# A change to a kernel

A Trainium2 kernel in raw Bass for eight cores. Each change is traced through the code before it is run; then its result is given, and at the end why.

## The inputs

From the reference program:

~~~python
D_MODEL = 1024
BATCH = 8
SEQ = 2048
DEPTH = 2
HEAD_DIM = 64
CONV_CH = D_MODEL // 4
LRU_WIDTH = D_MODEL // 4
LRU_HEADS = LRU_WIDTH // HEAD_DIM
ATT_WIDTH = D_MODEL // 2
ATT_HEADS = ATT_WIDTH // HEAD_DIM
D_MIX = CONV_CH + LRU_WIDTH + ATT_WIDTH
D_IN_PROJ = 2 * CONV_CH + 2 * LRU_WIDTH + 3 * ATT_WIDTH
IN_SPLITS = (CONV_CH, 2 * CONV_CH, 2 * CONV_CH + LRU_WIDTH, 2 * CONV_CH + 2 * LRU_WIDTH,
             2 * CONV_CH + 2 * LRU_WIDTH + ATT_WIDTH, 2 * CONV_CH + 2 * LRU_WIDTH + 2 * ATT_WIDTH)
CONV_KERNEL = 31
LRU_CONV_KERNEL = 4
LRU_C = 8.0
DILATED_PATTERNS = ((128, 1), (512, 4), (2048, 16))
ROPE_THETA = 10000.0
N_MEM = 256
MEM_HEADS = 4
MEM_HEAD_DIM = D_MODEL // MEM_HEADS
D_FF = 2816
FFN_CONV_KERNEL = 3
EPS = 1e-6
def setup_inputs(seed: int = 0) -> dict:
    key = jax.random.key(seed)
    ks = iter(jax.random.split(key, 40))
    L = DEPTH
    f32 = jnp.float32
    def nrm(shape, fan_in):
        return jax.random.normal(next(ks), shape, f32) * (fan_in ** -0.5)
    def gain(shape):
        return 1.0 + 0.05 * jax.random.normal(next(ks), shape, f32)
    def bias(shape):
        return 0.02 * jax.random.normal(next(ks), shape, f32)
    x = jax.random.normal(next(ks), (BATCH, SEQ, D_MODEL), f32)
    mem = jax.random.normal(next(ks), (BATCH, N_MEM, D_MODEL), f32)
    u = jax.random.uniform(next(ks), (L, LRU_WIDTH), f32, 0.9, 0.999)
    a0 = u ** (1.0 / LRU_C)
    lru_lambda = jnp.log(a0) - jnp.log1p(-a0)
    blk = LRU_WIDTH // LRU_HEADS
    return {
        "x": x,
        "mem": mem,
        "g_mix_pre": gain((L, D_MODEL)),
        "w_in": nrm((L, D_MODEL, D_IN_PROJ), D_MODEL),
        "conv_w": nrm((L, CONV_KERNEL, CONV_CH), CONV_KERNEL),
        "conv_b": bias((L, CONV_CH)),
        "conv_ln_g": gain((L, CONV_CH)),
        "conv_ln_b": bias((L, CONV_CH)),
        "lru_conv_w": nrm((L, LRU_CONV_KERNEL, LRU_WIDTH), LRU_CONV_KERNEL),
        "lru_conv_b": bias((L, LRU_WIDTH)),
        "lru_w_a": nrm((L, LRU_HEADS, blk, blk), blk),
        "lru_b_a": bias((L, LRU_WIDTH)),
        "lru_w_i": nrm((L, LRU_HEADS, blk, blk), blk),
        "lru_b_i": bias((L, LRU_WIDTH)),
        "lru_lambda": lru_lambda,
        "w_out": nrm((L, D_MIX, D_MODEL), D_MIX),
        "g_mix_post": gain((L, D_MODEL)),
        "g_mem_pre": gain((L, D_MODEL)),
        "g_mem_kv": gain((L, D_MODEL)),
        "w_mem_q": nrm((L, D_MODEL, D_MODEL), D_MODEL),
        "w_mem_kv": nrm((L, D_MODEL, 2 * D_MODEL), D_MODEL),
        "w_mem_o": nrm((L, D_MODEL, D_MODEL), D_MODEL),
        "g_mem_post": gain((L, D_MODEL)),
        "g_ffn_pre": gain((L, D_MODEL)),
        "w_up": nrm((L, D_MODEL, 2 * D_FF), D_MODEL),
        "ffn_conv_w": nrm((L, FFN_CONV_KERNEL, 2 * D_FF), FFN_CONV_KERNEL),
        "ffn_conv_b": bias((L, 2 * D_FF)),
        "w_down": nrm((L, D_FF, D_MODEL), D_FF),
        "g_ffn_post": gain((L, D_MODEL)),
    }
~~~

## The kernel

This version passes the check below. Parts that the changes do not touch are left out, as marked.

~~~python
import contextlib
import numpy as np
import concourse.bass as bass
import concourse.mybir as mybir
from concourse.bass_utils import run_bass_kernel_spmd
F32 = mybir.dt.float32
BF16 = mybir.dt.bfloat16
AF = mybir.ActivationFunctionType
ALU = mybir.AluOpType
S = 2048
D = 1024
NL = 2
TB = 512
# ... lines 14 to 17 left out
HT = 1024
# ... lines 19 to 23 left out
for _n, _w in [("g_mix_pre", 8), ("g_mix_post", 8), ("g_mem_pre", 8), ("g_mem_kv", 8), ("g_mem_post", 8),
               ("g_ffn_pre", 8), ("g_ffn_post", 8), ("conv_w", 64), ("conv_b", 2), ("conv_ln_g", 2),
               ("conv_ln_b", 2), ("lru_conv_w", 8), ("lru_conv_b", 2), ("lru_b_a", 2), ("lru_b_i", 2),
               ("lru_lambda", 2), ("ffn_conv_w", 132), ("ffn_conv_b", 44)]:
    PC[_n] = _o
# ... lines 29 to 35 stand in the diff
              "den", "pn", "am", "bm", "wk0", "wk1", "wk2", "wk3", "wq0", "wq1", "wo0", "wo1", "ug", "halo", "tap", "gelu", "fix", "g", "wd0", "wd1", "wd2", "out"]
def tbs(tb):
    return slice(tb * TB, (tb + 1) * TB)
def hts(h):
    return slice(h * HT, (h + 1) * HT)
class Book:
# ... lines 42 to 48 left out
    def hit(self, sem, *events, by=1):
        self.count[sem] += by
        for e in events:
            self.spot[e] = (sem, self.count[sem])
        return self.handles[sem], by
    def due(self, engine, *events):
        args = []
        for e in events:
            if self.past is None:
                continue
            sem, value = self.past.spot[e]
            if self.seen.get((engine, sem), 0) < value:
                self.seen[(engine, sem)] = value
                args.append((self.handles[sem], value))
        return args
    def open_tile(self, tile, banks=1, hold=False, at=None):
        b = self.next_bank if at is None else at
        while at is None and b % banks or any(b + i in self.held for i in range(banks)):
            b = (b + 1) % 8
        self.next_bank = (b + banks) % 8
        emptied = []
        for i in range(b, b + banks):
            if i in self.in_bank and ("emptied", self.in_bank[i]) not in emptied:
                emptied.append(("emptied", self.in_bank[i]))
            self.in_bank[i] = tile
            if hold:
                self.held[i] = tile
        self.bank_of[tile] = b
        return b, emptied
    def close_tile(self, tile):
        self.held = {b: t for b, t in self.held.items() if t != tile}
# ... lines 80 to 87 left out
    def slot(self, ring, key):
        return (self if self.past is None else self.past).slot_of.get((ring, key), 0)
class Weave:
# ... lines 91 to 99 left out
    def tick(self):
        for one in list(self.sides):
            if one[1] > 0:
                one[1] -= 1
            else:
                one[1] = one[2] - 1
                self.step(one)
# ... lines 107 to 109 left out
                self.step(one)
class Weights:
    def __init__(self):
# ... lines 113 to 119 stand in the diff
                self.order += [("up", l, h, gc, which) for gc in range(NGC) for which in range(2)]
        self.index = {w: n for n, w in enumerate(self.order)}
        self.asked = 0
    def slot(self, w):
        return self.index[w] % 4
def program(nc, bk, wts, dr, sb, psum):
    ps = [psum[:, b * TB:(b + 1) * TB] for b in range(8)]
    XH, HH, PAR, MSK, MEAN, IDENT, CST = (sb[n] for n in ("XH", "HH", "PAR", "MSK", "MEAN", "IDENT", "CST"))
# ... lines 128 to 134 stand in the diff
    G, WD, GT, UU, YFX, FIX = (sb[n] for n in ("G", "WD", "GT", "UU", "YFX", "FIX"))
    YFH = [HH[h].rearrange("p c t -> p (c t)").bitcast(F32).rearrange("p (c t) -> p c t", c=4) for h in range(2)]
    EPSAP, ONEAP = CST[:, 0:1], CST[:, 1:2]
    def par(l, name, i=0):
        c = PC[name] + i
        return PAR[:, l, c:c + 1]
# ... lines 141 to 154 left out
    def pe_stat_y(pe, nm):
        tile = ("norm", nm)
        b, emptied = bk.open_tile(tile, 2, hold=True)
        for c in range(8):
# ... lines 159 to 162 left out
            mm.then_inc(*bk.hit("full", ("sq_used", nm, c), *([("full", tile)] if c == 7 else [])))
            yield
        bk.close_tile(tile)
    def pe_stat_x(pe, nm):
        tile = ("norm", nm)
        b, emptied = bk.open_tile(tile, 2, hold=True)
        for c in range(8):
            for tq in range(2):
                for w in bk.due("pe", ("consts",), ("sq", nm, c, tq), *(emptied if c == 0 else [])):
                    pe.wait_ge(*w)
                pe.matmul(ps[b + tq], MEAN, SQX[:, bk.slot("sqx", (nm, c, tq)), :], start=c == 0, stop=c == 7).then_inc(
                    *bk.hit("full", ("sq_used", nm, c, tq), *([("full", tile)] if c == 7 and tq == 1 else [])))
            yield
        bk.close_tile(tile)
    def act_root(act, nm, width=HT):
        tile = ("norm", nm)
        b = bk.bank(tile)
        slot, prev = bk.take("rs", 2, nm)
        for w in bk.due("act", ("consts",), ("full", tile), *[("rs_used", key) for key in prev]):
            act.wait_ge(*w)
        act.activation(out=RS[:, slot, 0:width], in_=psum[:, b * TB:b * TB + width], func=AF.Ln, bias=EPSAP, scale=1.0).then_inc(
            *bk.hit("rs", ("rs_ln", nm), ("emptied", tile)))
        for w in bk.due("act", ("rs_ln", nm)):
            act.wait_ge(*w)
        act.activation(out=RS[:, slot, 0:width], in_=RS[:, slot, 0:width], func=AF.Exp, scale=-0.5).then_inc(
            *bk.hit("rs", ("rs", nm)))
    def act_root_side(act, nm):
        act_root(act, nm)
        yield
    def act_pre(act, nm):
        l, kind, h = nm
# ... lines 194 to 201 stand in the diff
                    *bk.hit("sq", ("sq", nm, c, tq)))
# ... lines 203 to 220 stand in the diff
        return [("full", ("cs", l, h, 3, 1))] if kind == "ffn_pre" else []
    def dve_pre(dve, nm):
        l, kind, h = nm
        for c in range(8):
            for w in bk.due("dve", ("rs", nm), x_made(nm, c), *h_free(nm)):
                dve.wait_ge(*w)
            dve.scalar_tensor_tensor(out=HH[h][:, c, :], in0=XH[h][:, c, :], scalar=par(l, "g_" + kind, c),
                                     in1=RS[:, bk.slot("rs", nm), :], op0=ALU.mult, op1=ALU.mult).then_inc(
                *bk.hit("h", ("h", l, kind, c, h), *([("rs_used", nm)] if c == 7 else [])))
            yield
    def dve_post(dve, nm, src):
        l, kind, h = nm
        def scale(c):
            for w in bk.due("dve", ("rs", nm), ("y", l, kind, h, c)):
                dve.wait_ge(*w)
            dve.scalar_tensor_tensor(out=src(h, c), in0=src(h, c), scalar=par(l, "g_" + kind, c), in1=RS[:, bk.slot("rs", nm), :],
                                     op0=ALU.mult, op1=ALU.mult).then_inc(
                *bk.hit("ynorm", ("ynorm", nm, c), *([("rs_used", nm)] if c == 7 else [])))
        scale(0)
        for c in range(8):
# ... lines 241 to 244 left out
            dve.tensor_tensor(out=XH[h][:, c, :], in0=XH[h][:, c, :], in1=src(h, c), op=ALU.add).then_inc(
                *bk.hit("x", ("x", nm, c), ("y_used", l, kind, h, c)))
            yield
    def run(side):
        for _ in side:
            pass
# ... lines 251 to 253 left out
    def by(side, n):
# ... lines 255 to 258 left out
        b, emptied = bk.open_tile(tile)
        s = wts.slot(w)
        for kc in range(8):
# ... lines 262 to 264 left out
        mm.then_inc(*bk.hit("full", ("full", tile), *([("w_used", w)] if used else [])))
    def pe_half(pe, tile, w, rhs, events):
        b, emptied = bk.open_tile(tile, 2)
        s = wts.slot(w)
        for tq in range(2):
# ... lines 270 to 273 left out
        mm.then_inc(*bk.hit("full", ("full", tile), ("w_used", w)))
# ... lines 275 to 281 left out
    def pool_feed(pool, last):
        while wts.asked <= min(last, len(wts.order) - 1):
            n = wts.asked
            w = wts.order[n]
            for x in bk.due("pool", *([("w_used", wts.order[n - 4])] if n >= 4 else [])):
                pool.wait_ge(*x)
            pool.dma_start(out=WS[:, n % 4, :, :], in_=w_source(w)).then_inc(*bk.hit("ws%d" % (n % 4), ("w", w), by=16))
            wts.asked += 1
# ... lines 290 to 295 stand in the diff
            pe_half(pe, ("y", l, kind, h, oc), (wname, l, h, oc), lambda kc, tq: src(kc)[:, tbs(2 * h + tq)], lambda kc: mixed_made(l, h, kc))
            weave.tick()
    def act_y(act, l, kind, h, oc, dst, before):
        tile = ("y", l, kind, h, oc)
        nm = (l, kind, h)
        slot, prev = bk.take("sqy", 2, (nm, oc))
        for w in bk.due("act", ("full", tile), *[("sq_used", *key) for key in prev]):
            act.wait_ge(*w)
        act.activation(out=SQY[:, slot, :], in_=pair(bk.bank(tile)), func=AF.Square).then_inc(*bk.hit("sq", ("sq", nm, oc)))
# ... lines 305 to 307 left out
    def act_proj_out(act, weave, l, kind, h, free):
        for oc in range(8):
            act_y(act, l, kind, h, oc, yt, free(oc))
            weave.tick()
# ... lines 312 to 328 stand in the diff
            if h and i == 2:
                pe_gates(pe, l, 1)
        for ch in range(2):
# ... lines 332 to 337 left out
    def pe_tiles(pe, l, h, some):
        for name, ch, w in some:
            for tq in range(2):
                tb = 2 * h + tq
                pe_proj(pe, (name, l, ch, tb), ("in", l, h, w), h_rhs(tb), h_events(l, "mix_pre", tb), used=tq == 1)
    def pe_v(pe, l, blk):
        tile = ("v", l, blk)
        h, i = blk // 8, blk % 8
        b, emptied = bk.open_tile(tile)
        for kc in range(8):
            for w in bk.due("pe", *((("wv", l), *emptied) if kc == 0 else ()), ("h", l, "mix_pre", kc, h)):
                pe.wait_ge(*w)
            mm = pe.matmul(ps[b], HH[h][:, kc, 128 * i:128 * i + 128], WV[:, kc, :], start=kc == 0, stop=kc == 7)
# ... lines 351 to 357 stand in the diff
        for i in range(8):
            if i % 4 == 0:
                act_b(act, l, h, i // 4)
# ... lines 361 to 364 left out
            blk = 8 * h + i
# ... lines 366 to 368 left out
            act.copy(out=VS[:, blk % 2, :, :].rearrange("p a c -> p (a c)"), in_=ps[bk.bank(tile)]).then_inc(
# ... lines 370 to 379 left out
            act.dma_start(out=dr["vd"][:, 128 * blk:128 * blk + 128, :].rearrange("a t c -> t a c"), in_=VS[:, blk % 2, :, :]).then_inc(
                *bk.hit("vd%d" % (blk % 2), ("v_out", l, blk), by=16))
        for ch in range(2):
            for tq in range(2):
                tb = 2 * h + tq
                tile = ("a_gate", l, ch, tb)
                before = [("glu", l, *glu_at(4 * h + 2 * ch + tq - 2))] if 4 * h + 2 * ch + tq >= 2 else []
                for w in bk.due("act", ("full", tile), *stored(l, 0), *before):
                    act.wait_ge(*w)
                act.activation(out=SGT[:, tq, :], in_=ps[bk.bank(tile)], func=AF.Sigmoid).then_inc(
# ... lines 390 to 392 left out
    def act_b(act, l, h, ch):
        for tq in range(2):
            tb = 2 * h + tq
            tile = ("b_x", l, ch, tb)
            for w in bk.due("act", ("full", tile), *stored(l, 0)):
                act.wait_ge(*w)
            act.copy(out=BX[:, ch, 4 + tb * TB:4 + (tb + 1) * TB], in_=ps[bk.bank(tile)]).then_inc(
                *bk.hit("bx", ("bx", l, ch, tb), ("emptied", tile)))
        for tq in range(2):
            tb = 2 * h + tq
            tile = ("b_gate", l, ch, tb)
            for w in bk.due("act", ("full", tile)):
                act.wait_ge(*w)
            act.activation(out=BG[:, ch, tbs(tb)], in_=ps[bk.bank(tile)], func=AF.Gelu_apprx_tanh).then_inc(
                *bk.hit("bg", ("bg", l, ch, tb), ("emptied", tile)))
    def glu_at(n):
        return (n % 4) // 2, 2 * (n // 4) + n % 2
    def stored(l, h):
# ... lines 411 to 424 stand in the diff
                weave.tick()
                if h:
                    dve_lru(dve, l, 2 * i + qk)
# ... lines 428 to 430 left out
        if h == 0:
# ... lines 432 to 434 left out
            dve.memset(UPB[:, :, 0:32], 0.0).then_inc(*bk.hit("glu", ("upad", l)))
            dve.memset(BX[:, :, 0:4], 0.0).then_inc(*bk.hit("glu", ("bpad", l)))
        for ch in range(2):
            for tq in range(2):
# ... lines 439 to 442 left out
                dve.tensor_tensor(out=UPB[:, ch, 32 + tb * TB:32 + (tb + 1) * TB], in0=ps[bk.bank(tile)], in1=SGT[:, tq, :],
                                  op=ALU.mult).then_inc(*bk.hit("glu", ("glu", l, ch, tb), ("emptied", tile)))
# ... lines 445 to 465 left out
    def dve_taps(dve, l):
# ... lines 467 to 469 left out
        for ch in range(2):
            c0 = PC["conv_w"] + 32 * ch
            taps = PAR[:, l, c0:c0 + 32].unsqueeze(2).to_broadcast([128, 32, 32])
            eye = EYE.unsqueeze(1).to_broadcast([128, 32, 32])
            dve.tensor_tensor(out=TAPS[ch].rearrange("p c a j -> p (c a) j"), in0=eye, in1=taps, op=ALU.mult).then_inc(
                *bk.hit("diag", ("diag", l, ch)))
    def rotation(h, g, tq, qk):
        n = 4 * (2 * g + tq) // 2 + qk
# ... lines 478 to 483 stand in the diff
        for i, (ab, cs) in enumerate(((0, 0), (1, 1), (0, 1), (1, 0))):
            tile = ("rope", l, g, tb, qk, ab)
            for w in bk.due("dve", ("full", tile), ("csn", l, tb), *([("rot", l, h, n - 1, i // 2)] if n else [])):
                dve.wait_ge(*w)
# ... lines 488 to 503 stand in the diff
        for a in range(4):
            pool.dma_start(out=GW[:, a, :], in_=dr["gw"][l, a]).then_inc(*bk.hit("gw", ("gw", l), by=16))
        pool_feed(pool, wts.index[("in", l, 1, 4)])
        for w in bk.due("pool", ("sq_used", (l, "mix_pre", 1), 7, 1)):
            pool.wait_ge(*w)
        pool.dma_start(out=MSK.rearrange("p a t -> p (a t)"), in_=dr["msk"]).then_inc(*bk.hit("masks", ("masks", l), by=16))
        pool_feed(pool, wts.index[("in", l, 1, 9)])
        pool_ub(pool, l, 0)
        pool_feed(pool, wts.index[("in", l, 1, 11)])
        pool_a2(pool, l, 0)
        pool_feed(pool, wts.index[("in", l, 1, 15)])
        pool_ub(pool, l, 1)
        pool_feed(pool, wts.index[("in", l, 1, 1)])
# ... lines 517 to 524 stand in the diff
            else:
                before = [("y_used", l - 1, "ffn_post", 0, 7)] if l else []
            for w in bk.due("sp", *before):
                sp.wait_ge(*w)
# ... lines 529 to 535 stand in the diff
                    *bk.hit("xin4", *[("x_in", 1, i) for i in range(4)], by=16))
        if h:
            for n in range(3):
                sp_taps(sp, l, n)
        for i, (g, tq) in enumerate(GROUPS):
            for qk in range(2):
                n, slot = rotation(h, g, tq, qk)
                for w in bk.due("sp", ("rot", l, h, n, 0), ("rot", l, h, n, 1)):
                    sp.wait_ge(*w)
                for hd in range(4):
# ... lines 546 to 552 stand in the diff
    def sp_store_x(sp, l, h, c):
        for w in bk.due("sp", ("x", (l - 1, "ffn_post", h), c)):
            sp.wait_ge(*w)
        sp.dma_start(out=dr["xd"][h, c], in_=XH[h][:, c, :]).then_inc(*bk.hit("xst%d" % h, ("x_stored", l, h), by=16))
# ... lines 557 to 561 left out
    def unit_parts(u):
# ... lines 563 to 565 left out
        if pat == 0:
            i0 = 4 * m + 2 * i
            blk = [slice(128 * n, 128 * n + 128) for n in range(i0 - 1, i0 + 2)]
# ... lines 569 to 596 left out
        b, emptied = bk.open_tile(tile, 2, at=2 * (t % 2))
# ... lines 598 to 607 left out
        mm.then_inc(*bk.hit("full", ("full", tile)))
# ... lines 609 to 646 left out
        mm.then_inc(*bk.hit("full", ("pv_done", l, u), *([("full", tile), ("full", sums)] if t in LAST else []),
                            *([("v_used", l, p, pat)] if m == 3 and i == 1 else [])))
    def pe_beside(pe, l, t):
        for tb in range(NTB):
# ... lines 651 to 677 left out
            mm.then_inc(*bk.hit("full", ("full", tile)))
    def pe_ln(pe, l, tb, kind):
        tile = (kind, l, tb)
        b, emptied = bk.open_tile(tile, at=7)
# ... lines 682 to 685 left out
        mm.then_inc(*bk.hit("full", ("full", tile)))
# ... lines 687 to 697 left out
            mm.then_inc(*bk.hit("full", ("full", tile), *([("lru_full", l, it)] if a else [])))
    def pe_gate(pe, l, it, n):
        ch, hf = it_at(it)
        a, tq = n // 2, n % 2
        tile = ("lru", l, it, n)
        b, emptied = bk.open_tile(tile, at=6)
        for w in bk.due("pe", *emptied, ("gw", l), ("ub", l, it)):
            pe.wait_ge(*w)
        pe.matmul(ps[6], GW[:, 2 * a + ch, :], UBS[hf][:, tbs(tq)], start=True, stop=True).then_inc(
            *bk.hit("full", ("full", tile), *([("lru_full", l, it)] if n == 3 else [])))
    def act_mix(act, l):
        for t in range(NU + 8):
            if t < NU:
# ... lines 711 to 713 left out
                dst, before = p_tile(l, u)
# ... lines 715 to 721 left out
    def act_den(act, l, p, m):
# ... lines 723 to 726 left out
        act.activation(out=R2[:, n % 2, :], in_=ps[5], func=AF.Ln, scale=float(D)).then_inc(*bk.hit("rinv", ("r_ln", l, p, m), ("emptied", tile)))
# ... lines 728 to 731 left out
        for tb in range(NTB):
# ... lines 733 to 762 left out
    def act_conv(act, l, tb, ch):
# ... lines 764 to 766 left out
        act.activation(out=AC[tb % 2][:, ch, :], in_=ps[6 + ch], func=AF.Identity, bias=par(l, "conv_b", ch), scale=1.0).then_inc(
            *bk.hit("conv", ("conv", l, ch, tb), ("emptied", tile)))
    def act_ln_log(act, l, tb):
        tile = ("norm", l, tb)
        for w in bk.due("act", ("full", tile), *([("scaled", l, 1, tb - 2)] if tb >= 2 else [])):
            act.wait_ge(*w)
        act.activation(out=RS[:, tb % 2, 0:TB], in_=ps[7], func=AF.Ln, bias=EPSAP, scale=D / 256.0).then_inc(
            *bk.hit("rs", ("ln_ln", l, tb), ("emptied", tile)))
    def act_ln_root(act, l, tb):
        for w in bk.due("act", ("ln_ln", l, tb)):
            act.wait_ge(*w)
        act.activation(out=RS[:, tb % 2, 0:TB], in_=RS[:, tb % 2, 0:TB], func=AF.Exp, scale=-0.5).then_inc(*bk.hit("rs", ("ln_rs", l, tb)))
    def act_silu_e(act, l, tb, ch):
        for w in bk.due("act", ("scaled", l, ch, tb), ("lam", l), *([("cat", l, ch, tb - 1)] if tb else [])):
            act.wait_ge(*w)
        act.activation(out=RS[:, ch, TB:HT], in_=AC[tb % 2][:, ch, :], func=AF.Exp, bias=CST[:, 14 + ch:15 + ch], scale=CST[:, 12 + ch:13 + ch]).then_inc(
# ... lines 783 to 793 left out
    def act_lambda(act, l):
        for w in bk.due("act", ("par",), ("consts",)):
            act.wait_ge(*w)
        act.activation(out=CST[:, 4:6], in_=PAR[:, l, PC["lru_lambda"]:PC["lru_lambda"] + 2], func=AF.Exp, scale=-1.0).then_inc(
            *bk.hit("lam", ("lam_e", l)))
        for w in bk.due("act", ("lam_e", l)):
            act.wait_ge(*w)
        act.activation(out=CST[:, 4:6], in_=CST[:, 4:6], func=AF.Ln, bias=ONEAP, scale=1.0).then_inc(*bk.hit("lam", ("lam_l", l)))
    def act_gates(act, l, it):
# ... lines 803 to 809 stand in the diff
        act_gate_ln(act, l, it, 0)
        act_gate_exp(act, l, it)
        act_decay(act, l, it)
        act_gate_ln(act, l, it, 1)
    def act_gate(act, l, it, n):
        ch, hf = it_at(it)
        a, tq = n // 2, n % 2
# ... lines 817 to 819 left out
        act.activation(out=(T1S, T3S)[a][hf][:, tbs(tq)], in_=ps[6], func=AF.Exp, bias=CST[:, 8 + 2 * a + ch:9 + 2 * a + ch], scale=-1.0).then_inc(
# ... lines 821 to 846 left out
    def pool_ub(pool, l, it):
        before = [("lru_full", l, it - 1)] if it % 2 else [("full", ("norm", (l - 1, "ffn_post", 1)))] if it == 0 and l else []
# ... lines 849 to 851 left out
    def pool_a2(pool, l, it):
# ... lines 853 to 855 left out
        pool.tensor_tensor(out=T1S[hf], in0=T2S[hf], in1=T2S[hf], op=ALU.mult).then_inc(*bk.hit("a2", ("a2", l, it)))
    def pool_mix(pool, l):
        for t in range(NU + 8):
            for tb in range(NTB):
# ... lines 860 to 862 left out
                if k in (9, 17):
# ... lines 864 to 866 left out
                    pool.tensor_copy(out=SQ[:, ch, :], in_=AC[tb % 2][:, ch, :]).then_inc(*bk.hit("sqp", ("mean_in", l, ch, tb)))
                if k == 17 + 2 * tb and tb % 2 == 0:
                    pool_a2(pool, l, 2 + tb // 2)
                if k == 20:
                    for ch in range(2):
# ... lines 872 to 874 left out
                        pool.tensor_tensor(out=SQ[:, 2 + ch, :], in0=a, in1=a, op=ALU.mult).then_inc(*bk.hit("sqp", ("norm_in", l, ch, tb)))
    def dve_mix(dve, l):
        for t in range(NU + 8):
            if 1 <= t <= NU:
                dve_mask(dve, l, t - 1)
            if t - LAG in LAST:
# ... lines 881 to 885 left out
                dve.tensor_copy(out=OS[:, n % 2, :], in_=ps[4]).then_inc(
                    *bk.hit("o_out", ("o_out", l, p, m), ("emptied", tile)))
            if t - LAG - 1 in LAST:
# ... lines 889 to 892 left out
                dve.tensor_tensor(out=QT[:, p, tbs(m)], in0=OS[:, n % 2, :], in1=R2[:, n % 2, :], op=ALU.mult).then_inc(
# ... lines 894 to 903 left out
    def dve_lambda(dve, l):
# ... lines 905 to 909 left out
        dve.tensor_scalar(out=CST[:, 4:6], in0=CST[:, 4:6], scalar1=-8.0, scalar2=None, op0=ALU.mult, op1=ALU.bypass).then_inc(
            *bk.hit("lamv", ("lam", l)))
    def dve_beside(dve, l, t):
        for tb in range(NTB):
# ... lines 914 to 920 left out
            if k in (25, 26):
# ... lines 922 to 924 left out
                dve.tensor_tensor(out=AC[tb % 2][:, ch, :], in0=AC[tb % 2][:, ch, :], in1=RS[:, tb % 2, 0:TB], op=ALU.mult).then_inc(
                    *bk.hit("ln", ("scaled", l, ch, tb)))
            if k in (29, 30):
# ... lines 928 to 930 left out
                dve.tensor_scalar(out=AC[tb % 2][:, ch, :], in0=AC[tb % 2][:, ch, :], scalar1=par(l, "conv_ln_g", ch),
                                  scalar2=par(l, "conv_ln_b", ch), op0=ALU.mult, op1=ALU.add).then_inc(*bk.hit("ln", ("z", l, ch, tb)))
            if k in (31, 32):
# ... lines 934 to 936 left out
                dve.tensor_tensor(out=CA[:, ch, tbs(tb)], in0=AC[tb % 2][:, ch, :], in1=RS[:, ch, TB:HT], op=ALU.mult).then_inc(
# ... lines 938 to 940 left out
        for tb in range(NTB):
# ... lines 942 to 944 left out
    def dve_tap(dve, l, it, j):
# ... lines 946 to 948 left out
        if j == 0:
            if it % 2:
                before = [("ub", l, it - 1), ("biu", l, it - 1)]
            elif hf:
                before = [*stored(l, 1), *moved(l, 1)]
            else:
                before = [("y_used", l - 1, "ffn_post", 1, 7)] if l else []
            for w in bk.due("dve", ("bpad", l), *[("bx", l, ch, tb) for tb in range(2 * hf + 2)], *before):
                dve.wait_ge(*w)
            dve.tensor_scalar(out=u, in0=src, scalar1=par(l, "lru_conv_w", 4 * ch), scalar2=par(l, "lru_conv_b", ch),
                              op0=ALU.mult, op1=ALU.add).then_inc(*bk.hit("u", ("u", l, it, 0)))
        else:
            for w in bk.due("dve", ("u", l, it, j - 1)):
                dve.wait_ge(*w)
            dve.scalar_tensor_tensor(out=u, in0=src, scalar=par(l, "lru_conv_w", 4 * ch + j), in1=u, op0=ALU.mult, op1=ALU.add).then_inc(
                *bk.hit("u", ("u", l, it, j)))
    def dve_recur(dve, l, it, n):
# ... lines 966 to 968 left out
        if n == 0:
            for w in bk.due("dve", ("b_ln", l, it), ("gate_l", l, it, 1)):
                dve.wait_ge(*w)
            dve.scalar_tensor_tensor(out=t3, in0=t1, scalar=0.5, in1=t3, op0=ALU.mult, op1=ALU.subtract).then_inc(*bk.hit("lru", ("share_ln", l, it)))
# ... lines 973 to 997 left out
        for h, c, before in ([(0, c, [("u", l, 3, 3), *[("x4", l, n) for n in (5, 6, 7)]]) for c in range(6)] + [(0, 6, [("cat", l, 1, 2)])] + [(1, c, [("lru_out", l, 3)]) for c in range(4)]
                             + [(0, 7, [("full", ("conv", l, 1, 3))])] + [(1, c, [("full", ("conv", l, 1, 3))]) for c in range(4, 8)]):
# ... lines 1000 to 1003 left out
    def sp_taps(sp, l, n):
        tb, ch = n // 2, n % 2
        before = [("full", ("conv", l, ch_, tb_)) for tb_, ch_ in [((n - 3) // 2, (n - 3) % 2)] if n >= 3]
# ... lines 1007 to 1014 left out
    def sp_values(sp, l, n):
        p, pat = n // 3, (2, 0, 1)[n % 3]
        slot, prev = bk.take("vr", 5, (p, pat)) if l == 0 else (bk.slot("vr", (p, pat)), [((n - 5) // 3, (2, 0, 1)[(n - 5) % 3])] if n >= 5 else [])
        before = [("v_used", l, *key) for key in prev]
# ... lines 1019 to 1032 left out
        sp.dma_start(out=dst.rearrange("p (m r) c -> p m r c", m=4) if pat == 1 else dst, in_=src).then_inc(
            *bk.hit("vr%d" % slot, ("v_in", l, p, pat), by=16))
    def pe_kv_stat(pe, l):
        nm = (l, "kv", 0)
        b, emptied = bk.open_tile(("norm", nm), hold=True)
# ... lines 1038 to 1044 left out
                    bk.close_tile(("norm", nm))
# ... lines 1046 to 1054 left out
        b, emptied = bk.open_tile(tile)
# ... lines 1056 to 1061 left out
        mm.then_inc(*bk.hit("full", ("full", tile)))
    def pe_a(pe, l, hd, d):
        tile = ("am", l, hd, d)
        b, emptied = bk.open_tile(tile, 2)
# ... lines 1066 to 1071 left out
        mm.then_inc(*bk.hit("full", ("full", tile), *([("w_used", ("mq", l, j)) for j in (2 * hd, 2 * hd + 1)] if d else [])))
    def pe_b(pe, l, hd, kt):
        tile = ("bm", l, 2 * hd + kt)
        b, emptied = bk.open_tile(tile, 2)
# ... lines 1076 to 1081 left out
        mm.then_inc(*bk.hit("full", ("full", tile), *([("w_used", ("mo", l, j)) for j in (2 * hd, 2 * hd + 1)] if kt else [])))
# ... lines 1083 to 1092 left out
            mm.then_inc(*bk.hit("full", ("full", tile)))
# ... lines 1094 to 1096 left out
        b, emptied = bk.open_tile(tile, 2)
# ... lines 1098 to 1102 left out
        mm.then_inc(*bk.hit("full", ("full", tile)))
    def pe_s(pe, weave, l, h):
        for hd in range(4):
# ... lines 1106 to 1109 left out
        for tq in range(2):
# ... lines 1111 to 1140 left out
    def act_kv_norm(act, l):
        nm = (l, "kv", 0)
        for c in range(8):
            slot, prev = bk.take("sqx", 4, (nm, c))
# ... lines 1145 to 1158 left out
            *bk.hit(name, (name, l, i), ("emptied", tile)))
# ... lines 1160 to 1171 left out
        for hd in range(4):
# ... lines 1173 to 1192 left out
        nm = (l, "kv", 0)
# ... lines 1194 to 1253 left out
            mm.then_inc(*bk.hit("full", ("wd_used", l, n), *([("full", tile)] if part else [])))
# ... lines 1255 to 1324 left out
    def pool_wd(pool, l, n):
        oc, part = DOWN[n % len(DOWN)]
        if n == 0:
            before = [("full", ("y", l, "mem_post", 1, 7))]
        else:
            before = [("wd_used", l, n - 3)] if n >= 3 else []
# ... lines 1331 to 1334 left out
    def pool_product(pool, l, h, gc):
        before = []
        if gc == 0:
            before = [("full", ("y", l, "ffn_post", 0, 7))] if h else []
# ... lines 1339 to 1355 left out
    with nc.Block() as block:
# ... lines 1357 to 1457 left out
        def _(dve):
# ... lines 1459 to 1463 left out
            dve.memset(MEAN, 1.0 / D).then_inc(*bk.hit("consts", ("consts",)))
# ... lines 1465 to 1502 left out
                for h in range(2):
                    pool_ffn(pool, l, h)
        @block.sync
# ... lines 1506 to 1514 stand in the diff
                for h in range(2):
                    sp_project(sp, l, h)
                sp_mix(sp, l)
            for h in range(2):
                for c in range(8):
                    for w in bk.due("sp", ("x", (NL - 1, "ffn_post", h), c)):
                        sp.wait_ge(*w)
                    sp.dma_start(out=dr["outT"][c * 128:(c + 1) * 128, hts(h)], in_=XH[h][:, c, :]).then_inc(*bk.hit("out", ("out",), by=16))
            sp.wait_ge(bk.handles["out"], 16 * 16)
def sbuf_map(nc):
    base = -(-nc.sbuf_base // 64) * 64
    t = {}
# ... lines 1527 to 1532 stand in the diff
    xb = put("XA", [128, 8, HT], F32, xa)
    ha = put("XB", [128, 8, HT], F32, xb)
    o = put("HA", [128, 8, HT], BF16, ha)
    o = put("HB", [128, 8, HT], BF16, o)
    t["XH"], t["HH"] = [t["XA"], t["XB"]], [t["HA"], t["HB"]]
# ... lines 1538 to 1573 left out
    o = put("RT", [128, 4, TB], F32, o)
    o = put("VS", [128, 2, 4, 128], BF16, o)
    o = put("IDENT", [128, 128], BF16, o)
    o = put("GW", [128, 4, 128], BF16, o)
# ... lines 1578 to 1583 stand in the diff
    o = put("R2", [128, 2, TB], F32, o)
    o = put("AC1", [128, 2, TB], F32, o + 2 * TB * 4)
    put("EYE", [128, 32], BF16, z + 86272)
    t["AC"] = [t["AC0"], t["AC1"]]
# ... lines 1588 to 1607 left out
def build_once(past):
    nc = bass.Bass("TRN2", target_bir_lowering=False)
    dr = {}
    for name, shape in (("xT", [D, S]), ("memT", [D, NMEM]), ("par", [NL, 128, NPAR]), ("w_in", [NL, W_IN_EXT // 128, 128, 8, 128]),
# ... lines 1612 to 1615 left out
        dr[name] = nc.dram_tensor(name, shape, F32, kind="ExternalInput").ap()
    dr["vd"] = nc.dram_tensor("vd", [4, S, 128], BF16).ap()
    dr["xd"] = nc.dram_tensor("xd", [2, 8, 128, HT], F32).ap()
    dr["outT"] = nc.dram_tensor("outT", [D, S], F32, kind="ExternalOutput").ap()
    with contextlib.ExitStack() as es:
        sb = sbuf_map(nc)
        psum = es.enter_context(nc.psum_tensor("psum", [128, 8 * TB], F32))
        handles = {s: es.enter_context(nc.semaphore("s_" + s)) for s in SEMAPHORES}
        bk = Book(handles, past)
# ... lines 1625 to 1644 left out
def _prep_shared(inp):
# ... lines 1646 to 1655 left out
    par = np.zeros((NL, 128, NPAR), np.float32)
# ... lines 1657 to 1683 left out
        "par": par, "w_in": tile_w(w_in_ext), "gw": gw, "w_out": tile_w(f(inp["w_out"])), "w_mq": np.ascontiguousarray(f(inp["w_mem_q"]).transpose(0, 2, 1)).reshape(NL, 8, 128, 8, 128),
# ... lines 1685 to 1702 left out
~~~

## The check

Each version is built for the chip and then run in the instruction-level simulator with its race detector on. The run must end, and the outputs must be finite and agree with the reference within bounds. A version can fail by a data race, a semaphore race, a deadlock, NaN or inf, wrong values, a read of memory that it has not written, or a refusal by the build. The simulator fills memory that was never written with NaN and refuses most reads of bytes that still belong to an earlier tile. The race detector takes semaphore waits and drains, with what follows from them, as order. Queue order serves between TensorE's matmuls and transposes, except in the row-tile case below; on another engine it does not order a compute instruction's write after an earlier compute instruction's read, whatever the distance. It also counts as data races, when nothing orders them, two engines on one PSUM bank and 32-partition quadrant, reads included; two matmuls from different row tiles of one tiling mode into one bank and quadrant; and two Pool instructions in which different Q7 cores both read or both write the same 16 partitions, the cores being counted from each operand's start partition. A wait on an engine's compute instruction covers its earlier compute instructions. Most reads of SBUF or PSUM bytes last written under another tensor's name are refused, padding included.

## Change 1, to the kernel above

~~~diff
--- before.py
+++ after.py
@@ -29,7 +29,7 @@
     _o += _w
 NPAR = -(-_o // 8) * 8
 W_IN_EXT = 2560
-SEMAPHORES = ["setup_sp", "setup_pool", "masks", "xin0", "xin1", "xin2", "xin3", "xin4", "sqv", "xst0", "xst1", "xre0", "xre1", "consts", "full", "sq", "rs", "h", "x",
+SEMAPHORES = ["setup_sp", "setup_pool", "masks", "xin0", "xin1", "xin2", "xin3", "xin4", "xin5", "xin6", "xin7", "xin8", "sqv", "xst0", "xst1", "xre0", "xre1", "consts", "full", "sq", "rs", "h", "x",
               "y", "ynorm", "ws0", "ws1", "ws2", "ws3", "wv", "gw", "csn0", "csn1", "rope", "rot", "mv0", "mv1", "mv2", "mv3", "xf0", "xf1", "xf2", "vs", "vd0", "vd1",
               "vr0", "vr1", "vr2", "vr3", "vr4", "pexp", "pmask", "o_out", "rinv", "attn", "diag", "glu_s", "glu", "conv", "ln", "silu",
               "bx", "bg", "lam", "lamv", "u", "ub", "gate", "decay", "beta", "a2", "sqp", "lru", "memx", "memn", "km", "vm", "pm",
@@ -113,7 +113,8 @@
         self.order = []
         for l in range(NL):
             for h in range(2):
-                self.order += [("in", l, h, i) for i in (4, 6, 8, 9, 10, 11, 5, 7, 12, 13, 14, 15, 2, 0, 3, 1)]
+                start = (8, 9, 10, 11, 4, 6) if l == 0 and h == 0 else (4, 6, 8, 9, 10, 11)
+                self.order += [("in", l, h, i) for i in start + (5, 7, 12, 13, 14, 15, 2, 0, 3, 1)]
             self.order += [("out", l, h, oc) for h in range(2) for oc in range(8)]
             self.order += [("mq", l, j) for j in range(4)] + [("mo", l, j) for j in range(4)]
             for h in range(2):
@@ -128,7 +129,7 @@
     SQY, SQX, RS, WS = (sb[n] for n in ("SQY", "SQX", "RS", "WS"))
     WV, VS, GW, CSN, RT, QT, KT, VR, PP, P2, OS, R2, CA = (
         sb[n] for n in ("WV", "VS", "GW", "CSN", "RT", "QT", "KT", "VR", "PP", "P2", "OS", "R2", "CA"))
-    UPB, STG, X4, TAPS, EYE, SGT, AC, BG, BX = (sb[n] for n in ("UPB", "STG", "X4", "TAPS", "EYE", "SGT", "AC", "BG", "BX"))
+    UPB, STGF, STG, X4, TAPS, EYE, SGT, AC, BG, BX = (sb[n] for n in ("UPB", "STGF", "STG", "X4", "TAPS", "EYE", "SGT", "AC", "BG", "BX"))
     UBS, US, T1S, T2S, T3S = (sb[n] for n in ("UBS", "US", "T1S", "T2S", "T3S"))
     SQ = SQY.rearrange("p a t -> p (a t)").rearrange("p (a t) -> p a t", a=4)
     MT, MN, KM, VM, AM, BM, PM, DN, WK, WQ, WO = (sb[n] for n in ("MT", "MN", "KM", "VM", "AM", "BM", "PM", "DN", "WK", "WQ", "WO"))
@@ -194,8 +195,6 @@
         for c in range(8):
             for tq in range(2):
                 slot, prev = bk.take("sqx", 4, (nm, c, tq))
-                if nm == FIRST and tq:
-                    continue
                 for w in bk.due("act", x_made(nm, c), *[("sq_used", *key) for key in prev]):
                     act.wait_ge(*w)
                 act.activation(out=SQX[:, slot, :], in_=XH[h][:, c, tbs(tq)], func=AF.Square).then_inc(
@@ -203,18 +202,43 @@
             yield
         act_root(act, nm)
         yield
-    FIRST = (0, "mix_pre", 0)
-    def dve_first(dve):
+    FIRSTQ = [(0, "mix_pre", 0, tq) for tq in range(2)]
+    def pe_first_stat(pe, tq):
+        nm = FIRSTQ[tq]
+        tile = ("norm", nm)
+        b, emptied = bk.open_tile(tile, hold=True)
         for c in range(8):
-            for w in bk.due("dve", x_made(FIRST, c), *([("sq_used", FIRST, c - 2, 1)] if c >= 2 else [])):
-                dve.wait_ge(*w)
-            x = XH[0][:, c, tbs(1)]
-            dve.tensor_tensor(out=SQX[:, bk.slot("sqx", (FIRST, c, 1)), :], in0=x, in1=x, op=ALU.mult).then_inc(
-                *bk.hit("sqv", ("sq", FIRST, c, 1)))
+            for w in bk.due("pe", ("consts",), ("sq", nm, c), *(emptied if c == 0 else [])):
+                pe.wait_ge(*w)
+            pe.matmul(ps[b], MEAN, SQX[:, 2 * tq + c % 2, :], start=c == 0, stop=c == 7).then_inc(
+                *bk.hit("full", ("sq_used", nm, c), *([("full", tile)] if c == 7 else [])))
+        bk.close_tile(tile)
+    def act_first(act, tq):
+        nm = FIRSTQ[tq]
+        for c in range(0, 8, 2):
+            for w in bk.due("act", ("x_in", 0, tq, c // 2), *([("sq_used", nm, c - 2)] if c else [])):
+                act.wait_ge(*w)
+            act.activation(out=SQX[:, 2 * tq, :], in_=XH[0][:, c, tbs(tq)], func=AF.Square).then_inc(*bk.hit("sq", ("sq", nm, c)))
+        act_root(act, nm, TB)
+    def dve_first(dve, tq):
+        nm = FIRSTQ[tq]
+        for c in range(1, 8, 2):
+            for w in bk.due("dve", ("x_in", 0, tq, c // 2), *([("sq_used", nm, c - 2)] if c > 1 else [])):
+                dve.wait_ge(*w)
+            x = XH[0][:, c, tbs(tq)]
+            dve.tensor_tensor(out=SQX[:, 2 * tq + 1, :], in0=x, in1=x, op=ALU.mult).then_inc(*bk.hit("sqv", ("sq", nm, c)))
+    def dve_first_pre(dve, tq):
+        nm = FIRSTQ[tq]
+        for c in range(8):
+            for w in bk.due("dve", ("rs", nm), ("x_in", 0, tq, c // 2)):
+                dve.wait_ge(*w)
+            dve.scalar_tensor_tensor(out=HH[0][:, c, tbs(tq)], in0=XH[0][:, c, tbs(tq)], scalar=par(0, "g_mix_pre", c),
+                                     in1=RS[:, bk.slot("rs", nm), 0:TB], op0=ALU.mult, op1=ALU.mult).then_inc(
+                *bk.hit("h", ("hq", c, tq), *([("h", 0, "mix_pre", c, 0)] if tq else []), *([("rs_used", nm)] if c == 7 else [])))
     def x_made(nm, c):
         l, kind, h = nm
         if kind == "mix_pre":
-            return ("x_in", h, c // 2) if l == 0 else ("x", (l - 1, "ffn_post", h), c)
+            return ("x_in", 1, c // 2) if l == 0 else ("x", (l - 1, "ffn_post", h), c)
         return ("x", (l, {"mem_pre": "mix_post", "ffn_pre": "mem_post"}[kind], h), c)
     def h_free(nm):
         l, kind, h = nm
@@ -290,6 +314,8 @@
     def h_rhs(tb):
         return lambda kc: HH[tb // 2][:, kc, tbs(tb % 2)]
     def h_events(l, kind, tb):
+        if l == 0 and kind == "mix_pre" and tb < 2:
+            return lambda kc: [("hq", kc, tb)]
         return lambda kc: [("h", l, kind, kc, tb // 2)]
     def pe_proj_out(pe, weave, l, wname, kind, h, src):
         for oc in range(8):
@@ -312,17 +338,27 @@
     GROUPS = [(g, tq) for g in range(2) for tq in range(2)]
     def pe_project(pe, weave, l, h):
         if l == 0 and h == 0:
-            run(pe_stat_x(pe, (l, "mix_pre", 0)))
+            pe_first_stat(pe, 0)
         if h == 0:
             weave.add(by(pe_stat_x(pe, (l, "mix_pre", 1)), 2), 2)
         for i, (g, tq) in enumerate(GROUPS):
-            if tq == 0:
+            first = l == 0 and h == 0 and g == 0
+            if tq == 0 and not first:
                 pe_tiles(pe, l, h, (("b_x", g, 4 + g), ("b_gate", g, 6 + g)))
+            if first and tq:
+                pe_first_stat(pe, 1)
             if h and i == 0:
                 pe_gates(pe, l, 0)
             tb = 2 * h + tq
             for j in range(4):
                 pe_proj(pe, ("rope", l, g, tb, j // 2, j % 2), ("in", l, h, 8 + 4 * g + j), h_rhs(tb), h_events(l, "mix_pre", tb), used=tq == 1)
+            if first:
+                if tq:
+                    pe_tiles(pe, l, h, (("b_x", g, 4 + g), ("b_gate", g, 6 + g)))
+                    for blk in range(4):
+                        pe_v(pe, l, blk)
+                        weave.tick()
+                continue
             for j in range(2):
                 pe_v(pe, l, 8 * h + 2 * i + j)
                 weave.tick()
@@ -351,7 +387,8 @@
         mm.then_inc(*bk.hit("full", ("full", tile)))
     def act_project(act, weave, l, h):
         if l == 0 and h == 0:
-            run(act_pre(act, (l, "mix_pre", 0)))
+            for tq in range(2):
+                act_first(act, tq)
         if h == 0:
             act_lambda(act, l)
             weave.add(by(act_pre(act, (l, "mix_pre", 1)), 2), 1)
@@ -411,14 +448,18 @@
         return [("x_stored", l, h)] if l else [("h", 0, "mix_pre", 7, h)]
     def dve_project(dve, weave, l, h):
         if l == 0 and h == 0:
-            dve_first(dve)
-            run(dve_pre(dve, (l, "mix_pre", 0)))
+            dve_first(dve, 0)
+            dve_first_pre(dve, 0)
         elif h == 0:
             post = dve_post(dve, (l - 1, "ffn_post", 1), yf)
             some(post, 2)
             weave.add(by(post, 2))
         for i, (g, tq) in enumerate(GROUPS):
             for qk in range(2):
+                if l == 0 and h == 0 and i == 0 and qk:
+                    dve_first(dve, 1)
+                if l == 0 and h == 0 and i == 1 and qk == 0:
+                    dve_first_pre(dve, 1)
                 if h == 0 and (i, qk) == (2, 1):
                     weave.add(by(dve_pre(dve, (l, "mix_pre", 1)), 3))
                 dve_rope(dve, l, h, g, tq, qk)
@@ -478,6 +519,8 @@
         return n, n % 4
     def moved(l, h):
         return [("moved", l, h, n) for n in range(8)]
+    def staged(l, h):
+        return STG[h] if l or h else STGF
     def dve_rope(dve, l, h, g, tq, qk):
         tb = 2 * h + tq
         n, slot = rotation(h, g, tq, qk)
@@ -488,16 +531,19 @@
             dve.tensor_tensor(out=RT[:, i, :], in0=ps[bk.bank(tile)], in1=CSN[:, tq, cs, :], op=ALU.mult).then_inc(
                 *bk.hit("rope", ("rope", l, h, n, i), *([("emptied", tile)] if i >= 2 else [])))
         for ab in range(2):
-            before = [("moved", l, h, n - 4)] if n >= 4 else [("h", l, "mix_pre", 7, 1), *stored(l, h)] if h else stored(l, h)
+            before = [("moved", l, h, n - 4)] if n >= 4 else [("h", l, "mix_pre", 7, 1), *stored(l, h)] if h else stored(l, h) if l else []
             for w in bk.due("dve", ("rope", l, h, n, 2 * ab + 1), *before):
                 dve.wait_ge(*w)
-            dve.tensor_tensor(out=STG[h][:, slot, ab, :], in0=RT[:, 2 * ab, :], in1=RT[:, 2 * ab + 1, :],
+            dve.tensor_tensor(out=staged(l, h)[:, slot, ab, :], in0=RT[:, 2 * ab, :], in1=RT[:, 2 * ab + 1, :],
                               op=(ALU.subtract, ALU.add)[ab]).then_inc(*bk.hit("rot", ("rot", l, h, n, ab)))
     def pool_project(pool, l):
         if l:
             for w in bk.due("pool", ("full", ("y", l - 1, "ffn_post", 1, 7))):
                 pool.wait_ge(*w)
-        pool_feed(pool, wts.index[("in", l, 0, 4)] + 3)
+        pool_feed(pool, wts.index[("in", l, 0, 4 if l else 8)] + 3)
+        if l == 0:
+            for w in bk.due("pool", *[("x_in", 0, 1, i) for i in range(4)]):
+                pool.wait_ge(*w)
         pool.dma_start(out=WV.rearrange("p k (a c) -> p k a c", a=4), in_=dr["w_in"][l, 16:20].rearrange("a p k c -> p k a c")).then_inc(
             *bk.hit("wv", ("wv", l), by=16))
         pool.dma_start(out=EYE, in_=dr["ident"][:, 128:160]).then_inc(*bk.hit("setup_pool", ("ident", l), by=16))
@@ -517,8 +563,14 @@
         pool_a2(pool, l, 1)
         pool_feed(pool, wts.index[("in", l, 1, 1)] + 4)
         pool_mix(pool, l)
+    def sp_first(sp, tq):
+        for c in range(8):
+            sp.dma_start(out=XH[0][:, c, tbs(tq)], in_=dr["xT"][c * 128:(c + 1) * 128, tbs(tq)]).then_inc(
+                *bk.hit("xin%d" % (5 * tq + c // 2), ("x_in", 0, tq, c // 2), by=16))
     def sp_project(sp, l, h):
         for tq in range(2):
+            if l == 0 and h == 0 and tq:
+                sp_first(sp, 1)
             tb = 2 * h + tq
             if h:
                 before = [("rope", l, 0, rotation(0, 1, tq, 1)[0], 3)]
@@ -529,7 +581,7 @@
             for i, name in enumerate(("cos", "sin")):
                 sp.dma_start(out=CSN[:, tq, i, :], in_=dr[name][:, tbs(tb)]).then_inc(*bk.hit("csn%d" % tq, ("csn", l, tb), by=16))
         if l == 0 and h == 0:
-            for w in bk.due("sp", ("w", ("in", 0, 0, 8))):
+            for w in bk.due("sp", ("w", ("in", 0, 0, 6))):
                 sp.wait_ge(*w)
             for c in range(8):
                 sp.dma_start(out=XH[1][:, c, :], in_=dr["xT"][c * 128:(c + 1) * 128, hts(1)]).then_inc(
@@ -546,7 +598,7 @@
                     for ab in range(2):
                         at = 64 * (hd % 2) + 32 * ab
                         sp.dma_start(out=(QT, KT)[qk][at:at + 32, 2 * g + hd // 2, tbs(2 * h + tq)],
-                                     in_=STG[h][32 * hd:32 * hd + 32, slot, ab, :]).then_inc(*bk.hit("mv%d" % slot, ("moved", l, h, n), by=16))
+                                     in_=staged(l, h)[32 * hd:32 * hd + 32, slot, ab, :]).then_inc(*bk.hit("mv%d" % slot, ("moved", l, h, n), by=16))
                 blk = 8 * h + 2 * i + qk
                 if l and h == 0:
                     sp_store_x(sp, l, 1, blk)
@@ -803,7 +855,7 @@
         ch, hf = it_at(it)
         for a in range(2):
             tile = ("lru", l, it, a)
-            for w in bk.due("act", ("full", tile), ("lam", l), *([("lru_out", l, 0)] if it else [])):
+            for w in bk.due("act", ("full", tile), ("lam", l), *([("lru_out", l, 0)] if it else moved(l, 0))):
                 act.wait_ge(*w)
             act.activation(out=(T1S, T3S)[a][hf], in_=pair(bk.bank(tile)), func=AF.Exp, bias=CST[:, 8 + 2 * a + ch:9 + 2 * a + ch], scale=-1.0).then_inc(
                 *bk.hit("gate", ("gate_e", l, it, a), ("emptied", tile)))
@@ -1506,9 +1558,7 @@
         def _(sp):
             for l in range(NL):
                 sp.dma_start(out=PAR[:, l, :], in_=dr["par"][l]).then_inc(*bk.hit("setup_sp", ("par",), by=16))
-            for c in range(8):
-                sp.dma_start(out=XH[0][:, c, :], in_=dr["xT"][c * 128:(c + 1) * 128, hts(0)]).then_inc(
-                    *bk.hit("xin%d" % (c // 2), ("x_in", 0, c // 2), by=16))
+            sp_first(sp, 0)
             for l in range(NL):
                 for c in range(8 if l else 0):
                     sp_store_x(sp, l, 0, c)
@@ -1527,6 +1577,7 @@
     def put(name, shape, dtype, offset):
         n = int(np.prod(shape[1:])) * (4 if dtype == F32 else 2)
         t[name] = nc.alloc_sbuf_tensor_at(name, shape, dtype, offset=offset)[:]
+        t[name + "_at"] = offset
         return offset + n
     o = base
     xa = base
@@ -1578,6 +1629,7 @@
     p = o
     for name in ("U", "T1", "T2", "T3"):
         p = put(name + "a", [128, HT], F32, p)
+    put("STGF", [128, 4, 2, TB], BF16, t["T2a_at"])
     for name in ("UB", "U", "T1", "T2", "T3"):
         t[name + "S"] = [t[name + "a"], t[name + "b"]]
     o = put("OS", [128, 2, TB], F32, o)
~~~

### Trace

1. Hunks in order.
 - `SEMAPHORES` gains xin5 to xin8.
 - `Weights.order` starts 8, 9, 10, 11, 4, 6 for (0,0).
 - `STGF` is unpacked.
 - `act_pre` loses its FIRST skip.
 - `FIRSTQ` functions replace `dve_first`: SQX slots 2*tq + c%2, a one-bank statistic, RS width TB, events `hq`.
 - `x_made` loses its half-0 case for l=0, and `h_events` uses `hq` for tb<2.
 - `pe_project`, `act_project` and `dve_project` get a reordered start.
 - `staged` picks STGF for (0,0), and `dve_rope` drops `stored` there.
 - - `pool_project` feeds from weight 8 and waits on the second half of XH[0].
 - `sp_first` splits the load of x. The XH[1] load waits for weight 6.
 - `act_gates` at it=0 adds `moved(l, 0)`.
 - `sbuf_map` records offsets and puts STGF at T2a.

2. x loads. `"xin%d" % (5 * tq + c // 2)` gives xin0 to 3 for tq=0 and xin5 to 8 for tq=1, two DMAs each, so each wait is for 32, the whole total. xin4 stays with half 1. `x_made` returns `("x_in", 1, c // 2)`, which matches the hit on xin4. No name is left without a hit in the printed lines.

3. SQX without the ring. For tq=0, act writes slot 0 for c=0,2,4,6 and DVE writes slot 1 for c=1,3,5,7; tq=1 uses 2 and 3. From the second trip each writer waits on `("sq_used", nm, c - 2)`, which is the same slot. Question: `act_first` never calls `bk.take("sqx", ...)`, so do the first four squares of (0,"mix_pre",1) overwrite slots still being read? Their `prev` is empty. However, `act_root(act, nm, TB)` waits `("full", tile)`, hit by the c=7 matmul, for both tq before act reaches those squares. That covers all earlier PE reads, and through PE the DVE writes. Closed.

4. RS. FIRSTQ[0] takes slot 0 and FIRSTQ[1] slot 1; (0,"mix_pre",1) takes slot 0 and waits `("rs_used", FIRSTQ[0])`, hit in `dve_first_pre` at c=7. Only columns 0:TB are written and read. This is sound.

5. PSUM and PE order, assuming the walk starts at bank 0: norm 0 in bank 0, rope tq=0 in 1 to 4, norm 1 in 5, rope tq=1 in 6,7,0,1, b tiles in 2 to 5, v in 6,7,0,1. Each reuse waits `emptied`. DVE runs rope n=0, `dve_first(1)`, rope n=1, `dve_first_pre(1)`, rope n=2. Rope n=0 and n=1 need only PE's first four tiles and CSN tb 0, so nothing here waits on its own successor. `pe_v` needs ("h",0,"mix_pre",kc,0), hit at tq=1, and it comes after tq=1's ropes.

6. Weights. PE uses 8 to 11 in both rope groups, then 4, 6, then v, then 5, 7, 12 and on, as the order lists them. Weight 6 has index 5, slot 1, and its load waits for weight 9's release in rope tq=1. SP sits on that wait without moving any rotation, but DVE first needs `moved` at n=4, in group 1. Pool's wait for x_in(0,1,·) depends only on DMAs SP issues before that wait. No cycle found.

7. STGF bytes: 4·2·512·2 = 8192 per partition. T2a and T3a are 4096 each, so STGF covers exactly these two. For (0,0) writes and reads use the name STGF. T3a's first later writer is `act_gates` it=0, and T2a's printed users follow it on the gate chain; the wait on `moved(l, 0)` orders them after the DMA reads. Dropping `stored` for (0,0) is consistent, since STGF no longer lies where STG[0] does.

8. Now that new wait, as semaphore arithmetic. `rotation` gives slot n%4, and each n issues 8 DMAs of 16 on `mv%d`, that is 128. On mv0 in layer 0: (0,0,n=0) reaches 128, (0,0,n=4) reaches 256, (0,1,n=0) 384, (0,1,n=4) 512. `due("act", ..., *moved(l, 0))` emits mv0..mv3 >= 128 and then mv0..mv3 >= 256.

9. Is >= 128 clean? DMAs of n=4 follow rot n=4, whose DVE waits `("moved", l, h, n - 4)`, so the first 128 have all landed before any of the next start. Closed.

10. Is >= 256 clean? The DMAs of (0,1,n=0) need `("rot", 0, 1, 0, ab)`. In `dve_rope` with h=1 and n=0, `before` is `[("h", l, "mix_pre", 7, 1), *stored(l, h)]`; at l=0 both name the same h event. No `moved(0,0,4)` appears: STG[1] is a different buffer, so none was needed. SP issues both batches on one queue, but the Trainium skill's DMA page says completion is not FIFO per issuing engine, and two DMAs in flight sharing a semaphore let the later one's early engine increments fill the earlier count. So mv0 can read 256 with part of (0,0,4) outstanding and part of (0,1,0) landed.

11. Does something else order (0,1,n=0)'s DMAs after act's wait, or after (0,0,4)'s landing?
 - SP at h=1 waits `("rope", l, 0, ..., 3)` for CSN, an event of DVE reading PSUM, not of a move.
 - PE issues `pe_gates(pe, l, 0)` and then rope h=1. The gates take two pairs of banks, and the four ropes following would reuse banks of earlier tiles such as b_x and b_gate rather than the gates' own, so act's gate reads are not shown to precede rope.
 - `sp_taps` runs before the h=1 moves, and some of its lines are left out; its visible `before` names only conv events for n >= 3. An unseen wait on the moves there would close this.

12. Why did the earlier waits on mv escape? The printed ones are `n - 4` within a half and `moved(l, 1)`. For h=1, n=4 the wait is mv0 >= 384, and at that point only 384 has been issued, so the count is unambiguous. `moved(l, 1)` asks for 512, likewise the total issued so far. A wait for 256 with a third batch possibly in flight is new in the printed lines. The same shape recurs on mv1 to mv3, and in layer 1, where `moved(1, 0)` is also waited for.

13. Consequence: the intended protection of STGF against the gates' overwrite rests on a threshold that different increments can meet. Timing probably lands the old moves long before, so values would likely be right, yet the ordering is not proved. A data race on T3a is the secondary form of the same fault.

14. Weighing: the reordered start, SQX, RS, PSUM and weights trace cleanly. The one fault found is act's wait for mv >= 256 beside the h=1 moves on the same semaphores. The forecast is a semaphore race there, with the left-out `sp_taps` lines as the main doubt.

Verdict before the run: it fails with a semaphore race (chance of passing: 36 in 100).

### Result

The version passed the check. It also gave the right result on a Trainium2 chip.

## Why change 1 passed

A near version deadlocked:

~~~text
DeadlockException: Deadlock detected!
simulate(): machine quiescent with 5 timeline(s) still parked — deadlock:
  Core 0: DVE waits for an instruction of its own.
  Core 0: DVE is stuck at I-17385 (EventSemaphore, just before kernel.py:535): s_h (Sem121) is 8 and must be >= 16. DVE I-17411 (TensorScalarPtr, kernel.py:235) would add 1, but comes 26 instructions after this wait, on the same engine; 95 more instructions would add to it.
[cut]
~~~

From that version to this one (the hunks that bear on the fault; 2 others are left out):

~~~diff
--- before.py
+++ after.py
@@ -520,4 +520,6 @@
     def moved(l, h):
         return [("moved", l, h, n) for n in range(8)]
+    def staged(l, h):
+        return STG[h] if l or h else STGF
     def dve_rope(dve, l, h, g, tq, qk):
         tb = 2 * h + tq
@@ -530,8 +532,8 @@
                 *bk.hit("rope", ("rope", l, h, n, i), *([("emptied", tile)] if i >= 2 else [])))
         for ab in range(2):
-            before = [("moved", l, h, n - 4)] if n >= 4 else [("h", l, "mix_pre", 7, 1), *stored(l, h)] if h else stored(l, h)
+            before = [("moved", l, h, n - 4)] if n >= 4 else [("h", l, "mix_pre", 7, 1), *stored(l, h)] if h else stored(l, h) if l else []
             for w in bk.due("dve", ("rope", l, h, n, 2 * ab + 1), *before):
                 dve.wait_ge(*w)
-            dve.tensor_tensor(out=STG[h][:, slot, ab, :], in0=RT[:, 2 * ab, :], in1=RT[:, 2 * ab + 1, :],
+            dve.tensor_tensor(out=staged(l, h)[:, slot, ab, :], in0=RT[:, 2 * ab, :], in1=RT[:, 2 * ab + 1, :],
                               op=(ALU.subtract, ALU.add)[ab]).then_inc(*bk.hit("rot", ("rot", l, h, n, ab)))
     def pool_project(pool, l):
@@ -597,5 +599,5 @@
                         at = 64 * (hd % 2) + 32 * ab
                         sp.dma_start(out=(QT, KT)[qk][at:at + 32, 2 * g + hd // 2, tbs(2 * h + tq)],
-                                     in_=STG[h][32 * hd:32 * hd + 32, slot, ab, :]).then_inc(*bk.hit("mv%d" % slot, ("moved", l, h, n), by=16))
+                                     in_=staged(l, h)[32 * hd:32 * hd + 32, slot, ab, :]).then_inc(*bk.hit("mv%d" % slot, ("moved", l, h, n), by=16))
                 blk = 8 * h + 2 * i + qk
                 if l and h == 0:
@@ -854,5 +856,5 @@
         for a in range(2):
             tile = ("lru", l, it, a)
-            for w in bk.due("act", ("full", tile), ("lam", l), *([("lru_out", l, 0)] if it else [])):
+            for w in bk.due("act", ("full", tile), ("lam", l), *([("lru_out", l, 0)] if it else moved(l, 0))):
                 act.wait_ge(*w)
             act.activation(out=(T1S, T3S)[a][hf], in_=pair(bk.bank(tile)), func=AF.Exp, bias=CST[:, 8 + 2 * a + ch:9 + 2 * a + ch], scale=-1.0).then_inc(
@@ -1627,4 +1630,5 @@
     for name in ("U", "T1", "T2", "T3"):
         p = put(name + "a", [128, HT], F32, p)
+    put("STGF", [128, 4, 2, TB], BF16, t["T2a_at"])
     for name in ("UB", "U", "T1", "T2", "T3"):
         t[name + "S"] = [t[name + "a"], t[name + "b"]]
~~~

The easiest place to break was the reordered DVE stream. In layer 0, half 0, DVE runs `dve_first_pre(dve, 0)`, then `dve_rope` for n=0, and reaches `dve_first_pre(dve, 1)` only before i=1. `stored(0, 0)` is `[("h", 0, "mix_pre", 7, 0)]`, which only the tq=1 call hits, at c=7.

The near version kept `if h else stored(l, h)`, so rope n=0 waited for it. The first call's eight increments leave s_h at 8; the second call's eight bring it to 16. The message says just that: "s_h (Sem121) is 8 and must be >= 16", with the next increment, I-17411, 26 instructions later on the same engine. The deciding rule comes from message and code: an in-order engine cannot pass a wait on its own later instruction.

The line that prevents it is `stored(l, h) if l else []`. The wait suggests that `STG[0]`, whose placement is not printed, reuses the bytes of half 0's input. Dropping the wait then needs another buffer, so `staged` gives `STGF`, placed at `T2a_at`: 8192 bytes per partition over T2a and T3a. Both the rope write and SP's read use `staged(l, h)`. `moved(l, 0)` in `act_gates` makes the first gate activations wait for those moves before T3a is overwritten. Removing that wait alone is not run.

The trace in hindsight. Steps 10, 13 and 14 went wrong, and step 11 was incomplete: step 13 built on step 10 and held the threshold, and with it T3a, to be unprotected, which the clean run contradicts. The arithmetic in steps 8 and 9 is right: 128 per batch, 256 for half 0, 384 after (0,1,0). Step 10 then passed from "no printed wait orders the next batch" to a race. Step 11 tried SP and PE routes but not DVE's own stream: half 0's tail in `dve_project`, before `dve.memset(UPB[:, :, 0:32], 0.0)`, precedes every half-1 `rot`, so a wait on the moves there would order both batches. The clean detector run means some order holds; which wait supplies it is not printed, so that tail is only a likely place. An unproved order was ranked as the finding.

Step 7 called dropping `stored` consistent by placement alone. Step 5 found no self-wait but never tried the old wait at rope n=0, where printed lines show the deadlock. Step 5's banks for v are also loose: `weave.tick()` can open the two-bank half-1 statistic between v tiles.

To carry over. When a stage is split and interleaved on an in-order engine, check every wait between the parts against the event the last part hits. Before calling a cumulative DMA count racy, follow the later batch's producer back through its own engine's stream.
